# A change to a kernel

A Trainium2 kernel in raw Bass. Each change is traced through the code before it is run; then its result is given, and at the end why.

## The inputs

From the reference program:

~~~python
D_MODEL = 1024
BATCH = 1
SEQ = 512
DEPTH = 1
DEC_BATCH = 8
DEC_SEQ = 8
PAST_LEN = 1024
PAGE_SIZE = 128
GLA_HEADS = 4
GLA_DK = 64
GLA_DV = 128
GLA_GATE_RANK = 16
GLA_TAU = 16.0
GLA_CHUNK = 64
NSA_HEADS = 8
NSA_KV_HEADS = 2
NSA_GROUP = NSA_HEADS // NSA_KV_HEADS
NSA_HD = 64
CMP_LEN = 32
CMP_STRIDE = 16
SEL_BLOCK = 64
N_SEL = 8
WINDOW = 512
NSA_QBLOCK = 128
N_EXPERTS = 32
TOP_K = 4
D_EXPERT = 1024
SWIGLU_LIMIT = 7.0
SWIGLU_ALPHA = 1.702
MOE_BLOCK = 128
RMS_EPS = 1e-6
NEG_INF = -1e30
FORCE_SCORE = 1e4
GLA_QK_WIDTH = GLA_HEADS * GLA_DK
GLA_WIDTH = GLA_HEADS * GLA_DV
NSA_WIDTH = NSA_HEADS * NSA_HD
NSA_KV_WIDTH = 2 * NSA_KV_HEADS * NSA_HD
IN_SPLITS = (GLA_QK_WIDTH, GLA_QK_WIDTH, GLA_WIDTH, GLA_WIDTH, GLA_GATE_RANK,
             NSA_WIDTH, NSA_KV_WIDTH, NSA_KV_WIDTH, NSA_KV_WIDTH, 3 * NSA_HEADS)
D_IN = sum(IN_SPLITS)
MIX_WIDTH = GLA_WIDTH + NSA_WIDTH
kernel_name = "hymba_gla_nsa_moe_adaln_step"
~~~

The reference program's inputs, by name, type and shape:

~~~text
x_prompt: float32 [1, 512, 1024]
x_sample: float32 [8, 8, 1024]
c_prompt: float32 [1, 1024]
c_sample: float32 [8, 1024]
cache_cmp: float32 [1, 80, 128, 2, 2, 64]
cache_sel: float32 [1, 80, 128, 2, 2, 64]
state_win: float32 [1, 8, 512, 2, 2, 64]
state_gla: float32 [1, 8, 4, 64, 128]
page_table: int32 [8, 8]
w_ada: float32 [1, 1024, 6144]
b_ada: float32 [1, 6144]
g_mix: float32 [1, 1024]
g_ffn: float32 [1, 1024]
w_in: float32 [1, 1024, 2856]
w_a2: float32 [1, 16, 256]
b_a: float32 [1, 256]
g_gla: float32 [1, 128]
phi_pe: float32 [1, 2, 32, 64]
phi_w: float32 [1, 2, 2048, 64]
w_out: float32 [1, 1024, 1024]
w_router: float32 [1, 1024, 32]
b_router: float32 [1, 32]
w_gate: float32 [1, 32, 1024, 1024]
b_gate: float32 [1, 32, 1024]
w_up: float32 [1, 32, 1024, 1024]
b_up: float32 [1, 32, 1024]
w_down: float32 [1, 32, 1024, 1024]
b_down: float32 [1, 32, 1024]
g_final: float32 [1024]
~~~

## The kernel

This version passes the check below. Parts that the changes do not touch are left out, as marked.

~~~python
from contextlib import ExitStack
import numpy as np
import concourse.bass as bass
from concourse import mybir
F32 = mybir.dt.float32
F32R = mybir.dt.float32r
BF16 = mybir.dt.bfloat16
I32 = mybir.dt.int32
U32 = mybir.dt.uint32
ALU = mybir.AluOpType
ACT = mybir.ActivationFunctionType
AX = mybir.AxisListType
P = 128
D = 1024
KT = D // P
SEQ = 512
NSEQ, TS = 8, 8
NTOK = SEQ + NSEQ * TS
TILES = [(t * P, P) for t in range(SEQ // P)] + [(SEQ, NSEQ * TS)]
NT = len(TILES)
ST = NT - 1
PAST, PAGE = 1024, 128
GH, DK, DV, GRANK, CHUNK = 4, 64, 128, 16, 64
KVH, GRP, HD = 2, 4, 64
NE, TOPK, DE = 32, 4, 1024
# ... lines 26 to 30 left out
ARENA = 53200
# ... lines 32 to 41 left out
NCMP_P = SEQ // GAPS - 1
NCMP_S = PAST // GAPS - 1
# ... lines 44 to 46 left out
    cols, parts, at = {}, [], 0
# ... lines 48 to 81 left out
CONST_COLS, CONST_ARRAY, N_CONST_A, N_CONST_B = constants()
class Core:
    def __init__(self, nc, ctx, io):
        self.nc, self.ctx, self.io = nc, ctx, io
        self.arena_at = (nc.sbuf_base + 31) // 32 * 32
        self.arena = ctx.enter_context(nc.sbuf_tensor("arena", [P, ARENA], F32))
        self.psum = ctx.enter_context(nc.psum_tensor("banks", [P, 8, 512], F32))
        self.top = 0
        self.sems, self.carried = [], []
    def sem(self, name, carry=False):
        s = self.nc.alloc_semaphore(name=name)
        (self.carried if carry else self.sems).append(s)
        return s
# ... lines 95 to 98 left out
    def named(self, name, at, words):
        return self.nc.alloc_sbuf_tensor_at(name, [P, words], F32, offset=self.arena_at + 4 * at)
    def take(self, words):
        at = self.top
        self.top += (words + 7) // 8 * 8
        return self.arena[:, at:at + words]
    def const(self, name):
        at, n = CONST_COLS[name]
        return self.consts[:, at:at + n]
class Stack:
    def __init__(self, core, at, end, tensor=None):
        self.tensor, self.at, self.end = core.arena if tensor is None else tensor, at, end
    def take(self, words):
        at = self.at
        self.at += (words + 7) // 8 * 8
        assert self.at <= self.end, (self.at, self.end)
        return self.tensor[:, at:at + words]
def linker(engine, sem, count=None):
    count = [0] if count is None else count
    def link(ins):
        count[0] += 1
        ins.then_inc(sem, 1)
        engine.wait_ge(sem, count[0])
    return link
# ... lines 123 to 125 left out
def project(core):
    nc, io, ps = core.nc, core.io, core.psum
    mod, proj, x, consts = core.mod, core.proj, core.x, core.consts
    ident = core.const("ident")
    own = Stack(core, core.z0, ARENA)
    CH = KT * CW
# ... lines 132 to 145 left out
    gT, stat = own.take(KT), own.take(2 * NT)
    pr = core.proj_flat
    c9, cexp, junk = pr[0:9, 0:D], pr[0:9, D:2 * D], pr[:, 2 * D:3 * D]
# ... lines 149 to 164 left out
    C_PS, ADA, XT = 0, 1, 4
    s_const, s_c, s_x, s_b, s_g = (core.sem(n) for n in ("const_in", "c_in", "x_in", "b_ada_in", "g_mix_in"))
# ... lines 167 to 172 left out
    s_one, s_rstd, s_xn, s_xT, s_xTa, s_xTd = (core.sem(n) for n in ("sumsq_filled", "rstd_ready", "x_normed", "normedT_ps", "normedT_by_act", "normedT_by_dve"))
# ... lines 174 to 178 left out
    s_dve, s_act = core.sem("dve_p1"), core.sem("act_p1")
    core.s_const = s_const
    core.mod_d = nc.dram_tensor("modulation", [9, 6 * D], F32).ap()
    core.s_modout = core.sem("mod_out", carry=True)
# ... lines 183 to 448 left out
QN, KSF, KWF, GQF, GKF, GAF, NF = 0, 4, 5, 6, 8, 10, 11
def gla(core):
    nc, io, ps = core.nc, core.io, core.psum
    proj, feat, mix = core.proj, core.feat, core.mix
    ident = core.const("ident")
    own = Stack(core, core.z0, core.z1 - 2 * DV - NSEQ * 2 * DV)
    CH = SEQ // CHUNK
# ... lines 456 to 473 left out
    s_out = core.s_state_out = core.sem("state_out", carry=True)
# ... lines 475 to 479 left out
    s_atp, s_att, s_u, s_s, s_o = (core.sem(n) for n in ("att_ps", "att_ready", "upd_ps", "state_ready", "o_ps"))
    s_kb, s_ub, s_dec, s_sb = (core.sem(n) for n in ("kb_ready", "updb_ps", "stateb_decayed", "stateb_ready"))
    s_osb, s_sq, s_ssq, s_er, s_gate = (core.sem(n) for n in ("o_copied", "o_squared", "o_sumsq", "r_sigmoid", "gate_ready"))
    s_dve, s_act = core.sem("dve_p2"), core.sem("act_p2")
    core.s_kvout = core.sem("kv_stored", carry=True)
    core.n_kvout = 0
# ... lines 486 to 490 left out
        bank, i, _ = KEYS[t]
# ... lines 492 to 552 left out
        def _(pool):
            pool.memset(att, 0.0).then_inc(s_zero, 1)
            pool.memset(qdb, 0.0).then_inc(s_zero, 1)
            pool.wait_ge(s_zero, 2)
            pool.memset(proj[64:P, ST, C_GV:C_GV + 512], 0.0).then_inc(s_zero, 1)
            pool.wait_ge(core.s_pageno, 16)
            pool.wait_ge(s_zero, 3)
            pool.memset(r4, 1.0).then_inc(s_zero, 1)
            for i, page in page_numbers(core, pool, 1, range(SLOTS // 2)):
                load_page(core, pool, 1, i, page)
# ... lines 563 to 851 left out
NTILE = NSEQ * PAST // (2 * PAGE)
SUBS = PAST // GAPS
def page_buffers(core):
    own = Stack(core, 0, core.z_consts)
    core.phi = own.take(2 * GAPS * P).rearrange("p (c l n) -> p c l n", c=2, l=GAPS)
    early = own.take(SLOTS // 2 * 512).rearrange("p (u n) -> p u n", u=SLOTS // 2)
    core.pages = [early[:, i, :] for i in range(SLOTS // 2)]
    core.pe_in = own.take(P)
    core.page_no = own.take(64).bitcast(I32)
    core.r4 = own.take(2 * GH * NT).rearrange("p (a t h) -> p a t h", a=2, t=NT)
    core.s_phi, core.s_pageno = (core.sem(n, carry=True) for n in ("phi_in", "page_numbers_in"))
    core.s_page = [[core.sem(f"page_in{i}_{u}", carry=True) for u in range(2)] for i in range(SLOTS)]
# ... lines 864 to 870 left out
def compress(core):
    nc, io, ps = core.nc, core.io, core.psum
    proj, ident = core.proj, core.const("ident")
    own = Stack(core, core.z0, core.z1)
    NB = NCMP_S
    core.kc = own.take((NSEQ + 1) * NB).rearrange("p (s n) -> p s n", n=NB)
    core.vc = own.take((NSEQ + 1) * P).rearrange("p (s n) -> p s n", n=P)
    kc, vc = core.kc, core.vc
    core.z_att = own.at
    phi, pe_in = core.phi, core.pe_in
    late = own.take(SLOTS // 2 * 512).rearrange("p (u n) -> p u n", u=SLOTS // 2)
    core.pages = pages = core.pages + [late[:, i, :] for i in range(SLOTS // 2)]
    HALF = NSEQ // 2
# ... lines 884 to 896 left out
    s_acc, s_part, s_whole, s_kc, s_vt = (core.sem(n) for n in ("sums_ps", "other_half_moved", "halves_added", "kc_ready", "vT_ready"))
# ... lines 898 to 901 left out
        src = ps[:, n % 4, :]
# ... lines 903 to 913 left out
        seqs, nb = (1, NCMP_P) if i == NSEQ else (HALF, NCMP_S)
# ... lines 915 to 917 left out
    s_norm, s_sq, s_ssq, s_ln, s_rs = (core.sem(n) for n in ("gla_normed", "gla_squared", "gla_sumsq", "gla_log", "gla_rstd"))
    r4, mix = core.r4, core.mix
    sq = own.take(2 * 512).rearrange("p (t d) -> p t d", t=2)
    with nc.Block() as block:
        @block.sync
        def _(sp):
            for i0 in range(SLOTS // 2, NTILE, 4):
                for i, page in page_numbers(core, sp, 0, range(i0, i0 + 4)):
                    if i >= SLOTS:
                        sp.wait_ge(s_tr, number[("tile", i - SLOTS)] + 1)
                    load_page(core, sp, 0, i, page)
            sp.wait_ge(core.s_kvout, core.n_kvout)
            sp.wait_ge(core.s_state_out, 32)
        @block.gpsimd
        def _(pool):
            for i0 in range(SLOTS // 2, NTILE, 4):
                for i, page in page_numbers(core, pool, 1, range(i0, i0 + 4)):
                    if i >= SLOTS:
                        pool.wait_ge(s_tr, number[("tile", i - SLOTS)] + 1)
                    load_page(core, pool, 1, i, page)
# ... lines 938 to 984 left out
        def _(act):
# ... lines 986 to 996 left out
            def finish(half):
                for c, dst in enumerate((kc, vT)):
                    act.wait_ge(s_whole, 4 * half + 2 * c + 2)
                    if half == 0 and c == 0:
                        act.wait_ge(s_whole, 4)
                    pe_bias = whole[:, 0, c, SUB_PE:SUB_PE + 1]
                    out = dst[:, HALF * half:HALF * (half + 1), 0:NCMP_S]
                    blocks = whole[:, half, c, 0:HALF * SUBS].rearrange("p (s n) -> p s n", n=SUBS)[:, :, 0:NCMP_S]
                    act.activation(out, blocks, ACT.Identity, bias=pe_bias).then_inc(s_vt if c else s_kc, 1)
                    if half == 0:
                        act.activation(dst[:, NSEQ, 0:NCMP_P], whole[:, 0, c, SUB_P:SUB_P + NCMP_P], ACT.Identity,
                                       bias=pe_bias).then_inc(s_vt if c else s_kc, 1)
# ... lines 1009 to 1026 left out
        def _(dve):
            def add_halves(half):
                n = subs(half)
                for g in range(4):
                    c, h = divmod(g, 2)
                    dve.wait_ge(s_part, 4 * half + g + 1)
                    rows = slice(64 * h, 64 * h + 64)
                    dve.tensor_tensor(whole[rows, half, c, 0:n - 1], ps[rows, 4 + g, h:n - 1 + h],
                                      part[rows, c, 1 - h:n - h], ALU.add).then_inc(s_whole, 1)
            def finish_mix(t):
                n = TILES[t][1]
                o = mix[0:n, t, 0:512]
                o4 = o.rearrange("p (h v) -> p h v", h=GH)
                dve.tensor_tensor(o4, o4, bcast(r4[0:n, 1, t, :], 2, DV), ALU.mult).then_inc(s_norm, 1)
                dve.wait_ge(s_norm, t + 1)
                dve.tensor_tensor(o, o, mix[0:n, t, 512:1024], ALU.mult)
            for n in range(1, FIRST, 2):
                evacuate(dve, n, dve.tensor_copy).then_inc(s_trd, 1)
                if n == 3:
                    o = mix[:, ST - 2:ST, 0:512]
                    dve.tensor_tensor(sq, o, o, ALU.mult).then_inc(s_sq, 1)
                if n == 5:
                    dve.wait_ge(s_sq, 1)
                    dve.reduce_sum(r4[:, 0, ST - 2:ST, :], sq.rearrange("p t (h v) -> p t h v", h=GH), AX.X).then_inc(s_ssq, 1)
                if n >= 9:
                    if n == 9:
                        dve.wait_ge(s_rs, 1)
                    finish_mix(n // 2 - 4)
            add_halves(0)
            for n in range(FIRST + 1 - FIRST % 2, LAST, 2):
                evacuate(dve, n, dve.tensor_copy).then_inc(s_trd, 1)
            add_halves(1)
            if LAST % 2 == 1:
                evacuate(dve, LAST, dve.tensor_copy).then_inc(s_trd, 1)
# ... lines 1061 to 1063 left out
    core.z_past = core.z1 - 4 * PAST // PAGE * 256 - 64
    top = Stack(core, core.z_past, core.z1)
    core.table = top.take(64).bitcast(I32)
    core.sel = top.take(4 * PAST // PAGE * 256).rearrange("p (u k n) -> p u k n", u=4, k=PAST // PAGE)
    core.win = core.proj[:, 0:ST, 0:SEQ // P * 256].rearrange("p u (k n) -> p u k n", k=SEQ // P)
    core.s_table = core.sem("table2_in", carry=True)
    more = core.feat.rearrange("p i n -> p (i n)")[:, GQF * NTOK:GQF * NTOK + 2 * SEQ // P * 256]
    core.more_win = more.rearrange("p (u k n) -> p u k n", u=2, k=SEQ // P)
    core.s_sel = [core.sem(f"sel_in{i}", carry=True) for i in range(HELD)]
    core.s_win = [core.sem(f"old_win_in{i}", carry=True) for i in range(HELD)]
# ... lines 1074 to 1091 left out
def prompt_attention(core):
    nc, io, ps = core.nc, core.io, core.psum
    proj, feat, mix, ident, kc, vc = core.proj, core.feat, core.mix, core.const("ident"), core.kc, core.vc
    past_buffers(core)
    own = Stack(core, core.z_att, core.z_past)
    core.gates = own.take(NT * 24).rearrange("p (t n) -> p t n", t=NT)
    core.identb = own.take(P // 2).bitcast(BF16)
    core.maskb = own.take((P + 256 + 8 + 8 * NCMP_P) // 2).bitcast(BF16)
    core.z_samp = own.at
    gates, identb, maskb = core.gates, core.identb, core.maskb
# ... lines 1102 to 1113 left out
    SC = HD ** -0.5
# ... lines 1115 to 1121 left out
    s_o, s_oc, s_back, s_ou = (core.sem(n) for n in ("poT_ps", "poT_copied", "po_ps", "po_used"))
    s_dve = core.sem("dve_p4")
# ... lines 1124 to 1138 left out
    with nc.Block() as block:
        @block.gpsimd
        def _(pool):
            for h in range(KVH):
                rows = slice(64 * (1 - h), 64 * (1 - h) + 64)
                pool.memset(kzc[rows, h * NCMP_P:(h + 1) * NCMP_P], 0.0).then_inc(s_zero, 1)
            pool.wait_ge(core.s_table, 16)
            for b in range(1, HELD, 2):
                load_past(core, pool, b, past_numbers(core, pool, b))
        @block.sync
        def _(sp):
            sp.dma_start(core.table[0:1, 0:NSEQ * PAST // PAGE],
                         core.io["page_table"].rearrange("b n -> (b n)").unsqueeze(0)).then_inc(core.s_table, 16)
            sp.wait_ge(core.s_table, 16)
            for b in range(0, HELD, 2):
                load_past(core, sp, b, past_numbers(core, sp, b))
        @block.scalar
        def _(act):
            def copy(o, s):
                return act.activation(o, s, ACT.Copy)
            act.activation(gates[:, 0:ST, :], proj[:, 0:ST, C_NG:C_NG + 24], ACT.Exp, scale=-1.0)
            act.activation(gates[0:64, ST, :], proj[0:64, ST, C_NG:C_NG + 24], ACT.Exp, scale=-1.0).then_inc(s_ge, 1)
            def exp_cmp(u):
                act.wait_ge(s_mc, u + 1)
                for h in range(KVH):
                    last = act.activation(pc[:, u % 2, h, :], ps[:, BACK, CMP + h * NCMP_P:CMP + (h + 1) * NCMP_P], ACT.Exp,
                                          scale=SC, bias=mx[:, u % 2, h:h + 1], accum_out=su[:, u % 2, h:h + 1])
                last.then_inc(s_pc, 1)
            def exps(u, b):
                nk = keys_of(u)
                act.wait_ge(s_m[b], u + 1)
                for h in range(KVH):
                    i = 2 + 2 * b + h
                    last = act.activation(pp[:, u % 2, b, h, 0:nk], ps[:, 2 * b + h, 0:nk], ACT.Exp, scale=SC,
                                          bias=mx[:, u % 2, i:i + 1], accum_out=su[:, u % 2, i:i + 1])
                last.then_inc(s_p[b], 1)
            def copy_out(u):
                act.wait_ge(s_o, u + 1)
                copy(oT, ps[:, OUT, 0:3 * P].rearrange("p (b n) -> p b n", b=3)).then_inc(s_oc, 1)
            exp_cmp(0)
            exps(0, 0)
            exps(0, 1)
            for u in range(NU):
                if u >= 1:
                    copy_out(u - 1)
                for r in (2, 4):
                    move(act, u, r, copy).then_inc(s_pta, 1)
                if u + 1 < NU:
                    exp_cmp(u + 1)
                    exps(u + 1, 0)
                    exps(u + 1, 1)
            copy_out(NU - 1)
        @block.vector
        def _(dve):
# ... lines 1193 to 1198 left out
            at = 0
# ... lines 1200 to 1234 left out
            def finish(u):
                t, g = divmod(u, GRP)
                dve.wait_ge(s_back, u + 1)
                o = ps[:, BACK, 0:6 * HD].rearrange("p (b n) -> p b n", b=6)
                dve.tensor_tensor(tmp, o, bcast(co[:, u % 2, :], 2, HD), ALU.mult).then_inc(s_ou, 1)
                dve.wait_ge(s_ou, u + 1)
                dst = mix[:, t, 512:1024].rearrange("p (h g d) -> p g h d", h=KVH, g=GRP)[:, g]
                link(dve.tensor_tensor(dst, tmp[:, 0:2, :], tmp[:, 2:4, :], ALU.add))
                link(dve.tensor_tensor(dst, dst, tmp[:, 4:6, :], ALU.add))
# ... lines 1244 to 1263 left out
        def _(pe):
# ... lines 1265 to 1307 left out
            def values(u):
                if u >= 1:
                    pe.wait_ge(s_oc, u)
                nb = u // GRP + 1
# ... lines 1312 to 1350 left out
def sample_attention(core):
    nc, io, ps = core.nc, core.io, core.psum
    proj, feat, mix, ident, kc, vc = core.proj, core.feat, core.mix, core.const("ident"), core.kc, core.vc
    gates, identb, maskb = core.gates, core.identb, core.maskb
    own = Stack(core, core.z_samp, core.z1 - 4 * PAST // PAGE * 256 - 64)
# ... lines 1356 to 1360 left out
    NU, SC = NSEQ // 2, HD ** -0.5
# ... lines 1362 to 1375 left out
    core.nsa_d = nsa_d = nc.dram_tensor("nsa_rows", [KVH, GRP, NSEQ, TS, HD], F32).ap()
# ... lines 1377 to 1393 left out
    core.s_rout = s_rout = [core.sem(f"res_out{u}", carry=True) for u in range(2)]
    s_dve = core.sem("dve_p5")
    def evacuate(eng, n, copy):
        kind, i, r = rounds[n]
        src = ps[:, T0 + n % 3, :]
        eng.wait_ge(s_tr, n + 1)
        if kind == "p":
            rows = 64 if r == 2 else P
            nb = 3 if r == 2 else 4
# ... lines 1403 to 1409 left out
    with nc.Block() as block:
        @block.sync
        def _(sp):
            sp.dma_start(gate_d, gates[0:R, ST, :]).then_inc(s_gd, 16)
            sp.wait_ge(s_gd, 16)
            for b in range(NSEQ):
                sp.dma_start(grow[64 * (b % 2):64 * (b % 2) + 64, b // 2, :],
                             gate_d[TS * b:TS * b + TS, :].rearrange("t (q b) -> q t b", b=3)).then_inc(s_gr, 16)
            for b in range(HELD, NSEQ, 2):
                pages = past_numbers(core, sp, b)
                sp.wait_ge(s_pv, (b - HELD) // 2 + 1)
                load_past(core, sp, b, pages)
            for i in range(NU):
                sp.wait_ge(s_res, i + 1)
                for s in range(2):
                    for h in range(KVH):
                        sp.dma_start(nsa_d[h, :, 2 * i + s, :, :],
                                     res[64 * s + 32 * h:64 * s + 32 * h + 32, i % 2, h * HD:(h + 1) * HD]
                                     ).then_inc(s_rout[i % 2], 16)
        @block.gpsimd
        def _(pool):
            pool.memset(qs, 0.0).then_inc(s_zero, 1)
            pool.memset(pc, 0.0).then_inc(s_zero, 1)
            for i in range(NU):
                b = 2 * i + HELD + 1
                if b < NSEQ:
                    pages = past_numbers(core, pool, b)
                    pool.wait_ge(s_pv, i + 1)
                    load_past(core, pool, b, pages)
        @block.scalar
        def _(act):
# ... lines 1441 to 1462 left out
            for i in range(NU):
                last = act.activation(pc[:, i, 0:NCMP_S], ps[:, O, CMP + i * NCMP_S:CMP + (i + 1) * NCMP_S], ACT.Exp, scale=SC,
                                      bias=mxc[:, i:i + 1], accum_out=suc[:, i:i + 1])
# ... lines 1466 to 1560 left out
        def _(pe):
# ... lines 1562 to 1570 left out
            def keys(i):
                for r in range(6):
# ... lines 1573 to 1580 left out
                    for k in range(4):
                        src = past_page(core, b, 4 * q + k)[:, 0:P] if q < 2 else past_window(core, b)[:, k, 0:P]
# ... lines 1583 to 1613 left out
            def values(i):
# ... lines 1615 to 1617 left out
                def group(br, terms):
# ... lines 1619 to 1657 left out
def routing_tables(core):
    words = 3 * 512
    own = Stack(core, 0, words, core.named("routing", core.z_consts - words, words))
    core.xg = own.take(D)
    core.row_of, core.weight_of = own.take(NSLOT).bitcast(I32), own.take(NSLOT)
    core.tokens, core.none = own.take(1).bitcast(I32), own.take(1).bitcast(I32)
    core.blocks = own.take(NSLOT + 5).bitcast(I32)
    core.eye, core.unit = own.take(P), own.take(1)
    core.s_xg = core.sem("rows_gathered", carry=True)
def write_table(core, dve, link, k0, k1, bank):
    src = core.psum[:, bank, 0:2 * (k1 - k0)].rearrange("p (w k) -> p w k", w=2)
# ... lines 1669 to 1684 left out
    pool.indirect_dma_start(core.xg, None, core.h2_d, bass.IndirectOffsetOnAxis(ap=core.tokens.bitcast(U32), axis=0),
                            bounds_check=NTOK - 1, oob_is_err=False).then_inc(core.s_xg, 16)
def output_and_router(core):
    nc, io, ps = core.nc, core.io, core.psum
    x, mix, ident = core.x, core.mix, core.const("ident")
    routing_tables(core)
    own = Stack(core, core.pf, core.z1)
    core.gate2 = own.take(2 * D).rearrange("p (w n) -> p w n", w=2)
    core.z_moe = own.at
    mixT = own.take(KT * NTOK).rearrange("p (k n) -> p k n", k=KT)
    wout = own.take(KT * D).rearrange("p (k n) -> p k n", k=KT)
    gate2 = core.gate2
    core.w, core.mats, core.s_w = expert_weights(core)
# ... lines 1698 to 1710 left out
    gffn, br, junk = own.take(D), own.take(NE), own.take(D)
# ... lines 1712 to 1715 left out
    stat = own.take(2 * NT)
# ... lines 1717 to 1723 left out
    cnt, nover, oend, ones = (own.take(NE) for _ in range(4))
# ... lines 1725 to 1738 left out
    core.ffn_d = nc.dram_tensor("ffn_rows", [NTOK, D], F32).ap()
# ... lines 1740 to 1746 left out
    s_dve, s_act, s_pool = core.sem("dve_p6"), core.sem("act_p6"), core.sem("pool_p6")
    s_x, s_first = [core.sem(f"x_again_in{t}") for t in range(NT)], core.sem("first_rows_ready")
# ... lines 1749 to 1753 left out
    with nc.Block() as block:
        @block.sync
        def _(sp):
# ... lines 1757 to 1764 left out
            def load_x(t):
                t0, n = TILES[t]
                src = io["x_prompt"][0, t0:t0 + n, :] if t < ST else io["x_sample"].rearrange("b t d -> (b t) d")
# ... lines 1768 to 1776 left out
            for s in range(NSEQ):
                rows = slice(TS * s, TS * s + TS)
                sp.dma_start(ex[rows, 1, :, :].rearrange("p v n -> p (v n)"),
                             core.mod_d[1 + s:2 + s, 2 * D:5 * D].to_broadcast([TS, 3 * D])).then_inc(s_exps, 16)
# ... lines 1781 to 1784 left out
            sp.dma_start(gate2[:, 0, :], core.mod_d[0:1, 5 * D:6 * D].to_broadcast([P, D])).then_inc(s_gate2, 16)
# ... lines 1786 to 1789 left out
            for t0, n in TILES:
                sp.dma_start(core.ffn_d[t0:t0 + n, :], zero[0:n, :]).then_inc(s_zo, 16)
# ... lines 1792 to 1803 left out
        def _(pool):
            link = linker(pool, s_pool)
            pool.memset(zero, 0.0).then_inc(s_zero, 1)
            pool.memset(core.none, 0).then_inc(s_first, 1)
            pool.memset(core.xg, 0.0).then_inc(s_first, 1)
            pool.wait_ge(s_b, 48)
            for a in range(3):
                if a < 2:
                    link(pool.tensor_copy(bparts[:, a, :], b32))
                    link(pool.tensor_tensor(b32, b32, bparts[:, a, :], ALU.subtract))
                else:
                    pool.tensor_copy(bparts[:, a, :], b32).then_inc(s_bp, 1)
            pool.wait_ge(s_bp, 1)
            pool.dma_start(core.bias_d.rearrange("e q a m n -> (e q) (a m n)"), bparts.rearrange("p a n -> p (a n)")
                           ).then_inc(s_bo, 16)
            pool.wait_ge(s_first, 2)
            pool.wait_ge(s_tab, 1)
            pool.tensor_tensor(core.tokens, core.row_of[:, 0:1], core.none, ALU.add).then_inc(s_first, 1)
            pool.wait_ge(s_first, 3)
            for u in range(2):
                pool.wait_ge(s_h2o[u], 16 * ((NT + 1 - u) // 2))
            gather_rows(core, pool)
            pool.wait_ge(s_bo, 16)
# ... lines 1827 to 1918 left out
        def _(act):
# ... lines 1920 to 1931 left out
            def weights(t):
                n = TILES[t][1]
                act.wait_ge(s_nv, t + 1)
                act.activation(wt[0:n, t, :], v8[0:n, t, 0:TOPK], ACT.Exp, bias=nv0[0:n, t:t + 1],
                               accum_out=wsum[0:n, t:t + 1]).then_inc(s_ew, 1)
            preload()
            for t, (t0, n) in enumerate(TILES):
                if t == ST:
                    act.wait_ge(s_yp, NT)
                    act.activation(junk[0:n, 512:1024], ps[64:64 + n, 4, :], ACT.Copy).then_inc(s_upper, 1)
# ... lines 1942 to 1945 left out
                link(act.activation(stat[0:n, NT + t:NT + t + 1], stat[0:n, t:t + 1], ACT.Ln,
                                    scale=1.0 / D, bias=core.const("eps")[0:n, :]))
                act.activation(stat[0:n, NT + t:NT + t + 1], stat[0:n, NT + t:NT + t + 1], ACT.Exp,
                               scale=-0.5).then_inc(s_rs, 1)
# ... lines 1950 to 1956 left out
        def _(dve):
# ... lines 1958 to 1960 left out
            dve.tensor_copy(onesb, bcast(core.const("one")[:, 0], 1, P)).then_inc(s_wb, 1)
# ... lines 1962 to 2018 left out
            for t, (t0, n) in enumerate(TILES):
# ... lines 2020 to 2036 left out
                dve.wait_ge(s_x[t], 16)
# ... lines 2038 to 2043 left out
                dve.wait_ge(s_rs, t + 1)
# ... lines 2045 to 2067 left out
            one = slice(0, 1)
            link(dve.tensor_tensor(cmpk[one], bcast(oend[one, :], 1, OVER), bcast(core.const("iota_k")[one, 0:OVER], 2, NE),
                                   ALU.is_le))
            link(dve.tensor_reduce(ek[one, NE:NSLOT], cmpk[one], AX.X, ALU.add))
            link(dve.tensor_scalar(ek[one, NE:NSLOT], ek[one, NE:NSLOT], float(NE - 1), None, ALU.min))
            for i in range(5):
                link(dve.tensor_scalar(ek[one, NSLOT + i:NSLOT + i + 1], oend[one, NE - 1:NE], float(NE - i), None, ALU.add))
            dve.tensor_copy(core.blocks[one, :], ek[one, :])
# ... lines 2076 to 2078 left out
QK = KT // 4
N_SPLIT = 2 * 4 * QK * D + 4 * KT * P
LANDING = 6
def expert_weights(core):
    words = ARENA - N_SPLIT - core.z_moe
    core.moe = Stack(core, 0, words, core.named("expert_buffers", core.z_moe, words))
    w = core.moe.take(LANDING * QK * D).rearrange("p (s k n) -> p s k n", s=LANDING, k=QK)
    core.moe.end = LANDING * QK * D + 5 * D
    core.z_late = core.z_moe + core.moe.end
    mats = [core.io[n].rearrange("a e (p k) n -> (a e) p k n", k=KT) for n in ("w_gate", "w_up", "w_down")]
    return w, mats, [core.sem(f"w_in{i}", carry=True) for i in range(LANDING)]
def load_quarter(core, sp, e, m, q, place):
    sp.dma_start(core.w[:, place, :, :],
                 core.mats[m][bass.ds(e, 1), :, q * QK:(q + 1) * QK, :].rearrange("e p k n -> (e p) k n")
# ... lines 2093 to 2099 stand in the diff
    high, rest = [split[:, i * RING_Q * QK * D:(i + 1) * RING_Q * QK * D].rearrange("p (s k n) -> p s k n", s=RING_Q, k=QK)
                  for i in range(2)]
    xh, xl, ah, al = (split[:, n_split - (4 - i) * KT * P:n_split - (3 - i) * KT * P] for i in range(4))
    own = core.moe
    ident, one = core.eye, core.unit
    w, s_w = core.w, core.s_w
    bias = own.take(2 * 512 // 2).bitcast(BF16).rearrange("p (m n) -> p m n", m=2)
    ones = own.take(P // 2).bitcast(BF16)
    xg, tokens, none = core.xg, core.tokens, core.none
    g, u, s, y = (own.take(D) for _ in range(4))
    sums = [own.take(1), own.take(1)]
    row_out, weight_out = own.take(1).bitcast(I32), own.take(1)
    GB, UB, DB, TB = 0, 2, 4, 6
    s_bias = [core.sem(f"bias_in{i}") for i in range(3)]
    s_high, s_rest, s_used = (core.sem(n) for n in ("quarters_rounded", "quarters_split", "quarters_used"))
    s_xg = core.s_xg
    s_ones, s_rowo, s_xtp, s_xh, s_xt = (core.sem(n) for n in (
        "ones_ready", "weights_taken", "xT_ps", "xT_rounded", "xT_split"))
    s_g, s_u, s_sig, s_a, s_atp, s_ah, s_at = (core.sem(n) for n in (
        "gate_read", "up_read", "sigmoid", "act_ready", "aT_ps", "aT_rounded", "aT_split"))
    s_y, s_yo, s_t = core.sem("down_read"), core.sem("rows_added"), core.sem("swiglu_part")
    s_tok = core.sem("tokens_taken")
# ... lines 2122 to 2128 stand in the diff
    def first_of(prev):
        return 8 + 12 * prev
    def landed(j, prev):
# ... lines 2132 to 2137 left out
    with nc.Block() as block:
        @block.sync
        def _(sp):
            def expert(k):
                return sp.value_load(blocks[0:1, bass.ds(k, 1)], min_val=0, max_val=NE - 1)
            def biases(m, e, used):
                if used is not None:
                    sp.wait_ge(s_used, used)
                for c in range(2):
                    r0 = bias_row(m, c)
                    sp.dma_start(bias[r0:r0 + 3, m // 2, :].rearrange("a (q n) -> a q n", q=2),
# ... lines 2149 to 2173 left out
            nb, nb1 = used_blocks(sp, 2)
            step(1, 0)
            with sp.Fori(2, nb) as k:
                step(k, k - 1)
# ... lines 2178 to 2186 stand in the diff
            def take_waits(sem, n):
                if not is_zero(n):
                    pool.wait_ge(sem, n)
                pool.tensor_tensor(sums[s_sum.index(sem)], one, one, ALU.add).then_inc(sem, 1)
            def gather(k):
# ... lines 2192 to 2194 left out
                pool.wait_ge(s_xtp, k)
                take_waits(s_sum[0], k - 1)
                gather_rows(core, pool)
            def take_row(n, done):
                if not is_zero(done):
                    pool.wait_ge(s_yo, 16 * done)
                pool.tensor_tensor(row_out, core.row_of[:, bass.ds(done, 1)], none, ALU.add).then_inc(s_rowo, 1)
                pool.tensor_tensor(weight_out, core.weight_of[:, bass.ds(done, 1)], none.bitcast(F32), ALU.add).then_inc(s_rowo, 1)
            def add_rows(n, done):
                pool.wait_ge(s_rowo, 2 * n)
                pool.wait_ge(s_y, n)
                take_waits(s_sum[1], done)
                pool.indirect_dma_start(core.ffn_d, bass.IndirectOffsetOnAxis(ap=row_out.bitcast(U32), axis=0), y, None,
                                        bounds_check=NTOK - 1, oob_is_err=False, compute_op=ALU.add).then_inc(s_yo, 16)
            for k in range(1, 4):
                gather(k)
            take_row(1, 0)
            add_rows(1, 0)
            pool.wait_ge(s_tab, 1)
            with pool.Fori(4, nb) as k:
# ... lines 2215 to 2223 stand in the diff
                pe.wait_ge(s_bias[m], 32 * n)
                for c in range(2):
                    r0 = bias_row(m, c)
                    pe.matmul(ps[:, bank + c, :], ones[r0:r0 + 3, :], bias[r0:r0 + 3, m // 2, :], start=True, stop=False)
# ... lines 2228 to 2241 left out
            def turn(src, sem):
                v = src.rearrange("s (p k) -> s k p", k=KT)
                for kt in range(KT):
                    last = pe.transpose(ps[:, TB + kt // 4, (kt % 4) * P:(kt % 4 + 1) * P], v[:, kt, :], ident)
# ... lines 2246 to 2267 left out
            def down(n, done, before):
# ... lines 2269 to 2271 left out
                else:
                    pe.wait_ge(s_y, done)
# ... lines 2274 to 2277 left out
            nb, nb1, nb2, _ = used_blocks(pe)
# ... lines 2279 to 2281 left out
            def overflow():
                pe.wait_ge(s_over, 1)
                for t, (t0, n) in enumerate(TILES):
                    for j in range(TOPK):
                        last = pe.matmul(ps[:, DB, 0:2 * OVER], core.at_row[0:n, t, j, :],
# ... lines 2287 to 2299 left out
            with pe.Fori(2, nb1) as k:
                step(k, k - 1)
            step(nb1, nb2, last=True)
# ... lines 2303 to 2308 stand in the diff
                v, quarter, number = landed(j, prev)
                act.wait_ge(s_w[quarter % LANDING], 16 * (quarter // LANDING + 1) + (0 if prev is None else 32 * prev))
                if not (prev is None and j < RING_Q):
                    act.wait_ge(s_used, number - (RING_Q - 1))
                act.activation(high[:, j % RING_Q].bitcast(F32R), v, ACT.Copy).then_inc(s_high, 1)
            def rounded(dst, sem):
                act.activation(dst.bitcast(F32R), ps[:, TB:TB + 2, :].rearrange("p b n -> p (b n)"), ACT.Copy).then_inc(sem, 1)
            def rows_T(k):
                act.wait_ge(s_xtp, k + 1)
# ... lines 2318 to 2321 left out
            def sigmoid(k):
                act.wait_ge(s_g, k + 1)
                act.activation(s, g, ACT.Sigmoid, scale=ALPHA).then_inc(s_sig, 1)
            def weigh(n, done, used):
                act.wait_ge(s_used, used)
                act.wait_ge(s_rowo, 2 * n)
                if not is_zero(done):
                    act.wait_ge(s_yo, 16 * done)
                act.activation(y, ps[:, DB:DB + 2, :].rearrange("p b n -> p (b n)"), ACT.Copy, scale=weight_out
                               ).then_inc(s_y, 1)
# ... lines 2332 to 2335 left out
            nb, nb1, nb2, _ = used_blocks(act)
# ... lines 2337 to 2357 left out
            step(1, 0)
            with act.Fori(2, nb1) as k:
                step(k, k - 1)
# ... lines 2361 to 2366 stand in the diff
            dve.memset(ones, 1.0).then_inc(s_ones, 1)
            def rest_part(j, prev):
                v, _, number = landed(j, prev)
                dve.wait_ge(s_high, number + 1)
                dve.tensor_tensor(rest[:, j % RING_Q].bitcast(F32R), v, high[:, j % RING_Q], ALU.subtract).then_inc(s_rest, 1)
            def rest_T(hi, lo, sem, n, out):
                dve.wait_ge(sem, n)
                dve.tensor_tensor(lo.bitcast(F32R), ps[:, TB:TB + 2, :].rearrange("p b n -> p (b n)"), hi, ALU.subtract).then_inc(out, 1)
            def read_gate(k, used):
# ... lines 2376 to 2378 left out
                dve.tensor_scalar(g, ps[:, GB:GB + 2, :].rearrange("p b n -> p (b n)"), LIMIT, None, ALU.min).then_inc(s_g, 1)
            def read_up(k, used):
# ... lines 2381 to 2383 left out
                dve.tensor_scalar(u, ps[:, UB:UB + 2, :].rearrange("p b n -> p (b n)"), -LIMIT, LIMIT, ALU.max, ALU.min
# ... lines 2385 to 2396 left out
            place_overflow(core, dve, linker(dve, s_dve, dve_count)).then_inc(s_over, 1)
# ... lines 2398 to 2405 left out
            def step(k, prev, last=False):
                at = first_of(prev)
                for j in range(4, 7):
                    rest_part(j, prev)
                read_gate(k, at + 4)
                if is_zero(prev):
                    dve.wait_ge(s_ob, 1)
                    write_table(core, dve, linker(dve, s_dve, dve_count), NE, NSLOT, DB).then_inc(s_tab, 1)
# ... lines 2414 to 2417 left out
                read_up(k, at + 8)
# ... lines 2419 to 2423 left out
                    rest_part(j, k)
            step(1, 0)
            with dve.Fori(2, nb1) as k:
# ... lines 2427 to 2487 stand in the diff
KV = (2, KVH, HD)
OUTPUTS = [(1, SEQ, D), (NSEQ, TS, D), (1, 1, SEQ) + KV, (1, 1, SEQ) + KV, (1, 1, SEQ) + KV, (1, 1, GH, DK, DV),
           (1, NSEQ, TS) + KV, (1, NSEQ, TS) + KV, (1, NSEQ, SEQ) + KV, (1, NSEQ, GH, DK, DV)]
ZONE = ARENA - 22464 - NT * D - NF * NTOK
def build(nc, io, stages=None):
    with ExitStack() as ctx:
# ... lines 2494 to 2496 left out
        core.z_consts = core.top
        core.consts = core.take(N_CONST_A + N_CONST_B)
        core.pf = core.top
# ... lines 2500 to 2502 left out
        mixed = Stack(core, core.z1, ARENA)
        core.mix = mixed.take(NT * D).rearrange("p (t d) -> p t d", t=NT)
        core.feat = mixed.take(NF * NTOK).rearrange("p (i n) -> p i n", i=NF)
        for stage in stages or STAGES:
            stage(core)
            core.stage_done()
def kernel(**inputs):
# ... lines 2510 to 2513 left out
    for name in INPUTS:
        a = np.ascontiguousarray(inputs[name])
        arrays["in_" + name] = a
        io[name] = nc.dram_tensor("in_" + name, a.shape, mybir.dt.from_np(a.dtype), kind="ExternalInput").ap()
    arrays["consts"] = CONST_ARRAY
    io["consts"] = nc.dram_tensor("consts", CONST_ARRAY.shape, F32, kind="ExternalInput").ap()
    for i, shape in enumerate(OUTPUTS):
        io[f"out_{i}"] = nc.dram_tensor(f"out_{i}", shape, F32, kind="ExternalOutput").ap()
# ... lines 2522 to 2524 left out
~~~

## The check

Each version is built for the chip and then run in the instruction-level simulator with its race detector on. The run must end, and the outputs must be finite and agree with the reference within bounds. A version can fail by a data race, a semaphore race, a deadlock, NaN or inf, wrong values, a read of memory that it has not written, or a refusal by the build. The simulator fills memory that was never written with NaN and refuses most reads of bytes that still belong to an earlier tile.

## Change 1, to the kernel above

~~~diff
--- before.py
+++ after.py
@@ -2093,7 +2093,7 @@
                  ).then_inc(core.s_w[place], 16)
 RING_Q = 4
 def experts(core):
-    nc, ps = core.nc, core.psum
+    nc, io, ps = core.nc, core.io, core.psum
     blocks = core.blocks
     n_split = N_SPLIT
     split = core.named("split", ARENA - N_SPLIT, N_SPLIT)
@@ -2122,7 +2122,20 @@
     s_ob, s_tab, s_dve = core.sem("overflow_ps"), core.sem("overflow_table"), core.sem("dve_p7")
     s_over = core.sem("overflow_placed")
     dve_count = [0]
-    sums_buffers(core)
+    assert core.z_late + NT * D <= ARENA - N_SPLIT
+    x, f = (core.named(name, at, NT * D).rearrange("p (t d) -> p t d", t=NT) for name, at in (("x_final", 0), ("sums", core.z_late)))
+    gate2 = core.named("ffn_gates", core.pf, 2 * D).rearrange("p (w n) -> p w n", w=2)
+    consts = core.named("first_consts", core.z_consts, N_CONST_A)
+    iota, eps = (consts[:, CONST_COLS[name][0]:sum(CONST_COLS[name])] for name in ("iota_p", "eps"))
+    gfin, hot, junk, yg = xg, g[:, 0:NTOK], s, u
+    stat, row, rowf, rowt = own.take(2 * NT), own.take(1), own.take(1), own.take(NT)
+    FINAL = [ST] + list(range(ST))
+    GROUPS = [FINAL[0:3], FINAL[3:]]
+    BANK = {ST: GB, 0: UB, 1: TB, 2: DB, 3: GB}
+    s_f = [core.sem(f"sums_in{t}") for t in range(NT)]
+    s_gf, s_part, s_hot, s_yg, s_last, s_read = (core.sem(n) for n in (
+        "g_final_in", "x_without_last", "last_rows_marked", "last_rows_gated", "last_rows_ps", "last_rows_read"))
+    s_x, s_rs, s_o, s_out, s_act = (core.sem(n) for n in ("x_final", "rstd3_ready", "out_ready", "out_stored", "act_p7"))
     s_sum = [core.sem("gather_allowed"), core.sem("add_allowed")]
     def bias_row(m, c):
         return 64 * (m % 2) + 32 * c
@@ -2178,9 +2191,18 @@
             e = expert(nb1)
             quarters(2, e, nb1, 0)
             biases(2, e, first_of(nb1))
-            sp.wait_ge(s_yo, 16 * nb)
-            for t, (t0, n) in enumerate(TILES):
-                sp.dma_start(core.f[0:n, t, :], core.ffn_d[t0:t0 + n, :]).then_inc(core.s_f[t], 16)
+            sp.wait_ge(s_yo, 16 * nb1)
+            for t in FINAL:
+                t0, n = TILES[t]
+                sp.dma_start(f[0:n, t, :], core.ffn_d[t0:t0 + n, :]).then_inc(s_f[t], 16)
+            sp.wait_ge(s_xtp, nb)
+            sp.dma_start(gfin, io["g_final"].unsqueeze(0).to_broadcast([P, D])).then_inc(s_gf, 16)
+            for i, t in enumerate(FINAL):
+                t0, n = TILES[t]
+                sp.wait_ge(s_o, i + 1)
+                dst = io["out_0"][0, t0:t0 + n, :] if t < ST else io["out_1"].rearrange("b t d -> (b t) d")
+                sp.dma_start(dst, f[0:n, t, :]).then_inc(s_out, 16)
+            sp.wait_ge(s_out, 16 * NT)
         @block.gpsimd
         def _(pool):
             nb, nb1, nb2, nb3 = used_blocks(pool)
@@ -2215,9 +2237,10 @@
                 gather(k)
                 take_row(k - 2, k - 3)
                 add_rows(k - 2, k - 3)
-            for n, done in ((nb2, nb3), (nb1, nb2), (nb, nb1)):
+            for n, done in ((nb2, nb3), (nb1, nb2)):
                 take_row(n, done)
                 add_rows(n, done)
+            take_row(nb, nb1)
         @block.tensor
         def _(pe):
             def start_with_bias(m, n, bank):
@@ -2303,6 +2326,19 @@
             pe.wait_ge(s_a, nb)
             turn(u, s_atp)
             down(nb, nb1, first_of(nb1))
+            def last_rows(t, src):
+                t0, n = TILES[t]
+                for c in range(2):
+                    last = pe.matmul(ps[0:n, BANK[t] + c, :], hot[:, t0:t0 + n], src[:, c * 512:(c + 1) * 512], start=True, stop=True)
+                last.then_inc(s_last, 1)
+            pe.wait_ge(s_hot, NT)
+            pe.wait_ge(s_y, nb)
+            last_rows(ST, y)
+            pe.wait_ge(s_yg, 1)
+            for t in range(ST):
+                if t == 3:
+                    pe.wait_ge(s_read, 1)
+                last_rows(t, yg)
         @block.scalar
         def _(act):
             def high_part(j, prev):
@@ -2361,6 +2397,24 @@
             step(nb1, nb2, last=True)
             acts_T(nb)
             weigh(nb, nb1, first_of(nb1) + 4)
+            link = linker(act, s_act)
+            link(act.activation(row, one, ACT.Ln))
+            for i, group in enumerate(GROUPS):
+                for t in group:
+                    n = TILES[t][1]
+                    act.wait_ge(s_x, FINAL.index(t) + 1)
+                    link(act.activation(junk[0:n, :], x[0:n, t, :], ACT.Square, accum_out=stat[0:n, t:t + 1]))
+                for t in group:
+                    n = TILES[t][1]
+                    last = act.activation(stat[0:n, NT + t:NT + t + 1], stat[0:n, t:t + 1], ACT.Ln, scale=1.0 / D,
+                                          bias=eps[0:n, :])
+                link(last)
+                for t in group:
+                    n = TILES[t][1]
+                    act.activation(stat[0:n, NT + t:NT + t + 1], stat[0:n, NT + t:NT + t + 1], ACT.Exp, scale=-0.5
+                                   ).then_inc(s_rs, 1)
+                if i == 0:
+                    link(act.activation(row, one, ACT.Ln))
         @block.vector
         def _(dve):
             nb, nb1, nb2, _ = used_blocks(dve)
@@ -2427,61 +2481,39 @@
                 step(k, k - 1)
             step(nb1, nb2, last=True)
             rest_T(ah, al, s_ah, nb, s_at)
-def sums_buffers(core):
-    core.f = Stack(core, core.z_late, ARENA - N_SPLIT).take(NT * D).rearrange("p (t d) -> p t d", t=NT)
-    core.s_f = [core.sem(f"sums_in{t}", carry=True) for t in range(NT)]
-def combine(core):
-    nc, io = core.nc, core.io
-    x, gate2 = core.x, core.gate2
-    own = Stack(core, ARENA - N_SPLIT, ARENA)
-    f = core.f
-    junk, gfin = own.take(2 * D).rearrange("p (u d) -> p u d", u=2), own.take(D)
-    out = own.take(NT * D).rearrange("p (t d) -> p t d", t=NT)
-    stat = own.take(2 * NT)
-    s_gf, s_one, s_x, s_rs, s_o, s_out, s_act, s_dve = (core.sem(n) for n in (
-        "g_final_in", "stat_filled", "x_final", "rstd3_ready", "out_ready", "out_stored", "act_p8", "dve_p8"))
-    s_f = core.s_f
-    GROUPS = [(0, 3), (3, NT)]
-    with nc.Block() as block:
-        @block.sync
-        def _(sp):
-            sp.dma_start(gfin, io["g_final"].unsqueeze(0).to_broadcast([P, D])).then_inc(s_gf, 16)
+            link = linker(dve, s_dve, dve_count)
+            for t in FINAL:
+                n = TILES[t][1]
+                dve.wait_ge(s_f[t], 16)
+                link(dve.tensor_tensor(f[0:n, t, :], f[0:n, t, :], gate2[0:n, int(t == ST), :], ALU.mult))
+                dve.tensor_tensor(x[0:n, t, :], x[0:n, t, :], f[0:n, t, :], ALU.add).then_inc(s_part, 1)
+            dve.wait_ge(s_rowo, 2 * nb)
+            link(dve.tensor_copy(rowf, row_out))
             for t, (t0, n) in enumerate(TILES):
-                sp.wait_ge(s_o, t + 1)
-                dst = io["out_0"][0, t0:t0 + n, :] if t < ST else io["out_1"].rearrange("b t d -> (b t) d")
-                sp.dma_start(dst, out[0:n, t, :]).then_inc(s_out, 16)
-            sp.wait_ge(s_out, 16 * NT)
-        @block.scalar
-        def _(act):
-            link = linker(act, s_act)
-            act.wait_ge(s_one, 1)
-            for a, b in GROUPS:
-                for t in range(a, b):
-                    n = TILES[t][1]
-                    act.wait_ge(s_x, t + 1)
-                    last = act.activation(junk[0:n, t % 2, :], x[0:n, t, :], ACT.Square, accum_out=stat[0:n, t:t + 1])
-                    link(last)
-                r = stat[:, NT + a:NT + b]
-                link(act.activation(r, stat[:, a:b], ACT.Ln, scale=1.0 / D, bias=core.const("eps")))
-                act.activation(r, r, ACT.Exp, scale=-0.5).then_inc(s_rs, 1)
-        @block.vector
-        def _(dve):
-            link = linker(dve, s_dve)
-            dve.memset(stat, 1.0).then_inc(s_one, 1)
+                link(dve.tensor_scalar(rowt[:, t:t + 1], rowf, float(-t0), None, ALU.add))
+                dve.tensor_scalar(hot[:, t0:t0 + n], iota[:, 0:n], rowt[:, t:t + 1], None, ALU.is_equal
+                                  ).then_inc(s_hot, 1)
+            dve.wait_ge(s_part, NT)
+            dve.wait_ge(s_y, nb)
+            dve.tensor_tensor(yg, y, gate2[:, 0, :], ALU.mult).then_inc(s_yg, 1)
             def finish(t):
                 n = TILES[t][1]
-                dve.scalar_tensor_tensor(out[0:n, t, :], x[0:n, t, :], stat[0:n, NT + t:NT + t + 1], gfin[0:n, :],
+                dve.scalar_tensor_tensor(f[0:n, t, :], x[0:n, t, :], stat[0:n, NT + t:NT + t + 1], gfin[0:n, :],
                                          ALU.mult, ALU.mult).then_inc(s_o, 1)
-            for t, (t0, n) in enumerate(TILES):
-                dve.wait_ge(s_f[t], 16)
-                link(dve.tensor_tensor(f[0:n, t, :], f[0:n, t, :], gate2[0:n, int(t == ST), :], ALU.mult))
-                dve.tensor_tensor(x[0:n, t, :], x[0:n, t, :], f[0:n, t, :], ALU.add).then_inc(s_x, 1)
+            for i, t in enumerate(FINAL):
+                n = TILES[t][1]
+                added = ps[0:n, BANK[t]:BANK[t] + 2, :].rearrange("p b n -> p (b n)")
+                dve.wait_ge(s_last, i + 1)
+                if t == ST:
+                    dve.tensor_tensor(f[0:n, t, :], added, gate2[0:n, 1, :], ALU.mult).then_inc(s_read, 1)
+                    dve.wait_ge(s_read, 1)
+                    added = f[0:n, t, :]
+                dve.tensor_tensor(x[0:n, t, :], x[0:n, t, :], added, ALU.add).then_inc(s_x, 1)
             dve.wait_ge(s_gf, 16)
-            for i, (a, b) in enumerate(GROUPS):
+            for i, t in enumerate(FINAL):
                 dve.wait_ge(s_rs, i + 1)
-                for t in range(a, b):
-                    finish(t)
-STAGES = [project, gla, compress, prompt_attention, sample_attention, output_and_router, experts, combine]
+                finish(t)
+STAGES = [project, gla, compress, prompt_attention, sample_attention, output_and_router, experts]
 INPUTS = ["x_prompt", "x_sample", "c_prompt", "c_sample", "cache_cmp", "cache_sel", "state_win", "state_gla",
           "page_table", "w_ada", "b_ada", "g_mix", "g_ffn", "w_in", "w_a2", "b_a", "g_gla", "phi_pe", "phi_w", "w_out",
           "w_router", "b_router", "w_gate", "b_gate", "w_up", "b_up", "w_down", "b_down", "g_final"]
~~~

### Trace

1. The hunks, in order.
- Header: `io` is unpacked in `experts`.
- Setup: `sums_buffers(core)` goes. New named tensors are `x_final` at word 0, `sums` at `core.z_late`, `ffn_gates` at `core.pf` and `first_consts` at `core.z_consts`. Aliases are `gfin = xg`, `hot = g[:, 0:576]`, `junk = s`, `yg = u`. Four small takes, a bank map and about sixteen semaphores are added.
- Sync: the wait on `s_yo` drops from `16 * nb` to `16 * nb1`. Loads of `f`, the load of `gfin` and the five stores follow.
- Pool: the last `add_rows` goes and `take_row(nb, nb1)` stays.
- PE: `last_rows`, ten fp32 matmuls.
- ACT: the norm statistics. DVE: the gating, the one-hot, the sums and the finish.
- `combine` leaves `STAGES`.

2. Space. `core.moe.end = LANDING * QK * D + 5 * D` is 12288 + 5120 = 17408 words. After `w`, the printed takes are bias 512, ones 64, g/u/s/y 4096, sums 16, row_out 8 and weight_out 8, which makes 4704. The new ones are stat 10→16, row 8, rowf 8 and rowt 5→8, so 4744 of 5120 words. That leaves 376 words (1504 bytes). The new assert on `z_late + NT * D` states the bound that the old Stack enforced for the same take.

3. Are the aliases the right bytes? `core.gate2 = own.take(2 * D)` is the first take from `core.pf`, with the same rearrangement, so `ffn_gates` matches. `xg` comes from the routing tensor below `z_consts`, 1536 words, outside consts. `core.consts` is taken right at `z_consts`, so `first_consts` covers its first part. The take of `core.x` is in left-out lines; `x_final` at 0 agrees only if x is the first take. The width of `iota_p` and its place inside the A part are also left out. Neither can be decided here.

4. Block count on Pool. `take_row(1, 0)` and `add_rows(1, 0)` handle block 0. Trip k=4 gathers block 4 and adds n=2. The last trip k=nb-1 adds n=nb-3. The tail adds nb-2 and nb-1. Total adds are nb1, so `s_yo` ends at `16 * nb1`, exactly what sync waits for. `take_row(nb, nb1)` waits for the same value, then raises `s_rowo` to `2 * nb`. ACT's `weigh(nb, nb1, ...)` waits `s_rowo >= 2 * nb` and `s_yo >= 16 * nb1`, so `y` is overwritten only after DMA nb1 has read it. Can `s_yo` be met by a mixture of DMAs? Each add waits `s_y >= n`, and the weigh that raises it waits for the previous add's full count. One add is in flight at a time.

5. Does a cycle appear? DVE executes `rest_T(ah, al, s_ah, nb, s_at)` before it waits on `s_f`, so PE's `down(nb, ...)` gets its operand. `s_f` needs only add nb1 and sync's earlier quarters. `s_hot` follows `s_part`, PE follows `s_hot` and `s_y`, ACT follows `s_x`. ACT reaches its new code only after `weigh`, which does not depend on it. No loop of waits closes.

6. `gfin` over `xg`. Sync does `sp.wait_ge(s_xtp, nb)`. `rows_T(k)` waits `k + 1`, so nb means the last block's transposes have read `xg`. The last gather is k=nb1, whose data those transposes consumed. Nobody gathers afterwards. The DMA is ordered on both sides, and DVE waits `s_gf` for 16.

7. `hot` over `g`, `yg` over `u`, `junk` over `s`. DVE passed `s_ah >= nb`, hence PE's transposes of `u` finished, and those waited `s_a >= nb`, after the sigmoid and the products. So writing `g` and `u` is ordered. ACT writes `s` only after `s_x`, which DVE raises later than its products. Each Square is linked before the next reuses `junk`.

8. PSUM. ST uses banks 0-1, t=0 2-3, t=1 6-7, t=2 4-5, t=3 0-1 again.
- Gate and up banks were read by DVE before the activation.
- TB was read by ACT before `s_ah` and by DVE in `rest_T`, before `down` could run.
- DB was read by `weigh`, closed by `pe.wait_ge(s_y, nb)`.
- Reuse of 0-1: `if t == 3: pe.wait_ge(s_read, 1)`, raised by DVE's read of ST's result.
Each matmul fills at most 512 fp32 columns with `start=True`, alone in its bank, so the zero-region rule of the Trainium skill's PSUM page has no second group to damage. DVE takes one PSUM tensor per instruction, also as that page requires.

9. Arithmetic. `lhsT = hot[slot, token]`, `rhs = y[slot, :]`, giving for each token the sum over its slots. For t=0, `rowt = row`; for ST, `rowt = row - 512` against iota 0..63. A row of 576 or more matches nothing in any tile. For prompt rows the gate is one broadcast row, so multiplying `y` per slot is valid. For ST the gate varies by token and is applied after the matmul with `gate2[0:n, 1, :]`. The sum is x + gate·(f + last), as before. Could an empty slot now give 0·NaN? `xg` was memset to 0.0 and skipped rows keep finite values; `weight_of` comes from table writes partly left out. A nonfinite weight is not suggested by printed lines, yet is not excluded either.

10. DVE dependencies on itself. The Trainium skill's VectorE page says that DRAIN does not make a same-engine read-after-write safe. `rowf` is linked before `rowt`, and each `rowt` column before it serves as scalar. The product in `f` is linked before the add to `x`. `dve.wait_ge(s_part, NT)` covers the next write of `x` and of `f[ST]`. `s_read` is waited for before `added = f[0:n, t, :]` is read. The static `dve_count` continues the list already shared by `place_overflow` and `write_table`, whose printed uses outside the loop trips keep it fixed.

11. ACT. FINAL is [4,0,1,2,3], groups are [4,0,1] and [2,3]. `s_x` waits are 1,2,3 then 4,5, in the order in which DVE increments, and PE raises `s_last` in that same order. The removed `memset(stat, 1.0)` protected rows 64..127 of ST's column; the new Ln and Exp read only `[0:n]`, so those are never touched. The Ln of a group is linked on its last instruction; queue order is strict FIFO and completion of the last stands for the others here. `s_rs` rises once per tile and `finish` waits `i + 1`. The warm-up `Ln` reads `core.unit`, an operand Pool's `take_waits` already uses.

12. `finish` overwrites `f`, last read by the addition to `x`, which `s_x` → ACT → `s_rs` orders. Sync stores after `s_o`, and `s_out` is waited for at `16 * NT`. Every `f` load has its own semaphore.

13. Early reuse of `z_late`: loads now start after add nb1, rather than nb. Overflow placement served blocks long before that point, with its wait chain through `s_tab`. Block nb's own work uses `w`, split and moe, below or above this range.

14. Weighing. Counts, banks, aliases and orders close by printed lines. The remaining doubt is in left-out definitions: x's offset, `iota_p` and the empty-slot weights. The riskiest new access is the write of `gfin` over `xg`, closed by `sp.wait_ge(s_xtp, nb)`; next is bank 0-1 reuse, closed by `s_read`. The forecast is a pass.

Verdict before the run: it passes the check (chance of passing: 84 in 100).

### Result

The version read memory that it had not written, or went out of bounds.

~~~text
RuntimeError: Attempt to read data for sbuf tensor ffn_gates_7872 (id: 23) accessed memory that's potentially conflicting with
  - arena (line 87, 
~~~

## Trying a fix

The message names a read through `ffn_gates` of bytes still held by `arena`, the tensor allocated at line 87; its list is cut there. The number 7872 belongs to the read tensor's name. The gate rows are loaded by DMA through `core.gate2`, a take from `core.arena`. The change lays a new named tensor over `core.pf` and writes nothing through it, so the first DVE product with `gate2` reads another tensor's bytes. Step 3 compared addresses, not the tensor that holds the data. A repair must read through the view that wrote. The removed `combine` did so with `core.x`, `core.gate2` and `core.const("eps")`. `x_final` and `first_consts` have the same slip and are mended too. `sums` may stay: its own DMA writes it first.

~~~diff
--- before.py
+++ after.py
@@ -2124,8 +2124,7 @@
     dve_count = [0]
     assert core.z_late + NT * D <= ARENA - N_SPLIT
-    x, f = (core.named(name, at, NT * D).rearrange("p (t d) -> p t d", t=NT) for name, at in (("x_final", 0), ("sums", core.z_late)))
-    gate2 = core.named("ffn_gates", core.pf, 2 * D).rearrange("p (w n) -> p w n", w=2)
-    consts = core.named("first_consts", core.z_consts, N_CONST_A)
-    iota, eps = (consts[:, CONST_COLS[name][0]:sum(CONST_COLS[name])] for name in ("iota_p", "eps"))
+    x, gate2 = core.x, core.gate2
+    f = core.named("sums", core.z_late, NT * D).rearrange("p (t d) -> p t d", t=NT)
+    iota, eps = core.const("iota_p"), core.const("eps")
     gfin, hot, junk, yg = xg, g[:, 0:NTOK], s, u
     stat, row, rowf, rowt = own.take(2 * NT), own.take(1), own.take(1), own.take(NT)
~~~

The gates, the residual rows and both constants are now read through the arena, the tensor through which they were written, as `combine` read all but `iota_p`. No byte, count or semaphore changes, and the assumed offset 0 of x disappears. The remaining risk is a later fault that this early read hid, such as a value in an empty slot or left-out code that overwrote `iota_p`. The wait chains traced for the tail still hold, so a pass is likely. Chance of passing: 82 in 100.

The patched version was refused by the build.

~~~text
DOES NOT COMPILE: (TensorTensor: I-10097)Source Kernel "kernel:"File "kernel.py",line 2487 [INTERNAL_ERROR] [NCC_IBIR228] State buffer allocation failed: total size of tensors that need to be allocated in state buffer to execute I-10097 exceeds state buffer per-partition capacity.
Total accessed bytes per partition: 233288
Tensor details:
sums_7870: 20480 Bytes per Partition and total of: 2621440 Bytes in SB
arena: 212800 Bytes per Partition and total of: 27238400 Bytes in SB
sums_7870: 20480 Bytes per Partition and total of: 2621440 Bytes in SB
SB partition size: 229376
[cut]
~~~

### A second try, on top of the first

The first try's cause held but its patch fell short: the build now refuses it. One DVE TensorTensor touches `arena`, 212800 bytes, and `sums`, 20480; both sizes are the message's, as are 233288 accessed bytes against 229376 (its tail is cut). That is the gating product of `f` and `gate2`. An instruction on `arena` thus leaves about 16576 bytes for others. `expert_buffers` likely needs at least 90112, by the assert on `z_late`. So Square, Ln, `hot`, `yg` and `finish` would be refused next. The repair puts `f`, `stat` and `junk` in `arena`, the last two over `split`, which `weigh` has waited out. `hot` and `rowt` go in a small tensor over `g`, which pairs with either side. The gate follows the matmul on every tile, as on ST, so `yg` goes.

~~~diff
--- before.py
+++ after.py
@@ -2107,4 +2107,5 @@
     ones = own.take(P // 2).bitcast(BF16)
     xg, tokens, none = core.xg, core.tokens, core.none
+    g_at = core.z_moe + own.at
     g, u, s, y = (own.take(D) for _ in range(4))
     sums = [own.take(1), own.take(1)]
@@ -2125,14 +2126,17 @@
     assert core.z_late + NT * D <= ARENA - N_SPLIT
     x, gate2 = core.x, core.gate2
-    f = core.named("sums", core.z_late, NT * D).rearrange("p (t d) -> p t d", t=NT)
+    f = Stack(core, core.z_late, ARENA - N_SPLIT).take(NT * D).rearrange("p (t d) -> p t d", t=NT)
     iota, eps = core.const("iota_p"), core.const("eps")
-    gfin, hot, junk, yg = xg, g[:, 0:NTOK], s, u
-    stat, row, rowf, rowt = own.take(2 * NT), own.take(1), own.take(1), own.take(NT)
+    marks = core.named("last_marks", g_at, NTOK + 8)
+    gfin, hot, rowt = xg, marks[:, 0:NTOK], marks[:, NTOK:NTOK + NT]
+    tail = Stack(core, ARENA - N_SPLIT, ARENA)
+    stat, junk = tail.take(2 * NT), tail.take(D)
+    row, rowf = own.take(1), own.take(1)
     FINAL = [ST] + list(range(ST))
     GROUPS = [FINAL[0:3], FINAL[3:]]
     BANK = {ST: GB, 0: UB, 1: TB, 2: DB, 3: GB}
     s_f = [core.sem(f"sums_in{t}") for t in range(NT)]
-    s_gf, s_part, s_hot, s_yg, s_last, s_read = (core.sem(n) for n in (
-        "g_final_in", "x_without_last", "last_rows_marked", "last_rows_gated", "last_rows_ps", "last_rows_read"))
+    s_gf, s_part, s_hot, s_last, s_read = (core.sem(n) for n in (
+        "g_final_in", "x_without_last", "last_rows_marked", "last_rows_ps", "last_rows_read"))
     s_x, s_rs, s_o, s_out, s_act = (core.sem(n) for n in ("x_final", "rstd3_ready", "out_ready", "out_stored", "act_p7"))
     s_sum = [core.sem("gather_allowed"), core.sem("add_allowed")]
@@ -2334,9 +2338,8 @@
             pe.wait_ge(s_y, nb)
             last_rows(ST, y)
-            pe.wait_ge(s_yg, 1)
             for t in range(ST):
                 if t == 3:
                     pe.wait_ge(s_read, 1)
-                last_rows(t, yg)
+                last_rows(t, y)
         @block.scalar
         def _(act):
@@ -2494,6 +2497,4 @@
                                   ).then_inc(s_hot, 1)
             dve.wait_ge(s_part, NT)
-            dve.wait_ge(s_y, nb)
-            dve.tensor_tensor(yg, y, gate2[:, 0, :], ALU.mult).then_inc(s_yg, 1)
             def finish(t):
                 n = TILES[t][1]
@@ -2504,9 +2505,7 @@
                 added = ps[0:n, BANK[t]:BANK[t] + 2, :].rearrange("p b n -> p (b n)")
                 dve.wait_ge(s_last, i + 1)
-                if t == ST:
-                    dve.tensor_tensor(f[0:n, t, :], added, gate2[0:n, 1, :], ALU.mult).then_inc(s_read, 1)
-                    dve.wait_ge(s_read, 1)
-                    added = f[0:n, t, :]
-                dve.tensor_tensor(x[0:n, t, :], x[0:n, t, :], added, ALU.add).then_inc(s_x, 1)
+                dve.tensor_tensor(f[0:n, t, :], added, gate2[0:n, int(t == ST), :], ALU.mult).then_inc(s_read, 1)
+                dve.wait_ge(s_read, i + 1)
+                dve.tensor_tensor(x[0:n, t, :], x[0:n, t, :], f[0:n, t, :], ALU.add).then_inc(s_x, 1)
             dve.wait_ge(s_gf, 16)
             for i, t in enumerate(FINAL):
~~~

No tail instruction now pairs `arena` with `expert_buffers`: beside `arena` stand only PSUM, the 2336-byte marks tensor or `routing` with 6144 bytes. DVE raises `s_read` once per tile and waits `i + 1`; PE still needs only the first for banks 0-1. Every byte is read through the tensor that wrote it. The new risks are the overlay on `g`, ordered by `s_ah`, and the one on `split`, ordered by `s_used`. A fault in left-out code could still show. Chance of passing: 74 in 100.

The patched version passed the check.

The run confirms the last patch as a whole, in the simulator, not on a chip; no run tested the marks tensor or the `split` overlay alone. For the refused read the patch only quiets the check; its placement of operands meets the build's limit. It gives up the single gating of `y` before the prompt matmuls. The first cause's "loaded by DMA through `core.gate2`" is printed for plane 0; for plane 1, read first, it is a guess. The take of `core.x` and the writes of the residual rows and of the constants stand in left-out lines too, so that these were written through the arena is likewise inferred.

## Why change 1 failed

Two rules decide the case. By the check's statement and the first message, SBUF bytes are read under the tensor that wrote them. By the build's refusal, all tensors that one instruction touches must fit in a partition together, each at its full size and not only the slice in use. The first rule calls for `core.gate2`, `core.x` and `core.const`; the second then limits what may stand beside them.

Before the change `combine` met both: its gates, sums, statistics and scratch were all slices of `core.arena`, and so most likely was its residual, whose take is left out, so each instruction named one SBUF tensor. Moving the work into `experts` brought in operands of `expert_buffers`, and the new names kept the instructions small enough to build but broke the first rule. The first try mended that and met the second.

For `gate2` the address and row layout agree in the printed code, so a chip would read the right values. There the repair changes the handle and moves no data.

The trace in hindsight. Step 3 went wrong. It asked "Are the aliases the right bytes?" and closed with "so `ffn_gates` matches", comparing only offset and shape. `named` calls `alloc_sbuf_tensor_at`, a new tensor each time, while `Stack(core, core.pf, core.z1)` without a fourth argument slices `core.arena`; with the check's rule on an earlier tile's bytes, these printed lines showed the refusal. Step 14 repeated the slip when it said that the aliases "close by printed lines", and ranked `gfin` over `xg` as riskiest, though `sp` writes `gfin` through the handle that DVE reads.

The first try took the arena handles without adding up the tensors of one instruction. `ARENA` is 53200 words, and the named `sums` another 5120, so the total could be found from printed lines, and the Trainium skill's SBUF page gives 224 KiB active per partition. That the build adds overlapping tensors at their full sizes showed only in the refusal.

Step 11's claim that completion of the last Ln "stands for the others" leans on strict FIFO alone, and the trace cites no completion rule for it; the patched version retains these lines, so the check accepts them. Step 9 took "iota 0..63" as given, while the contents of `iota_p` are not printed. The word counts of step 2 recount correctly: 4704, 4744 and 376.

To carry over. When a change re-creates existing SBUF data as a new fixed-address tensor, check for each such name that a write goes through it before its first read; a matching address and shape do not satisfy this simulator. When the handle is changed back, add up the full sizes of the tensors that each instruction touches against the partition.
